# A change to a kernel

A Trainium2 kernel in raw Bass. Each change is traced through the code before it is run; then its result is given, and at the end why.

## The inputs

From the reference program:

~~~python
D_MODEL = 1024
BATCH = 1
SEQ = 256
DEPTH = 2
HEAD_DIM = 64
MOBA_HEADS = 8
MOBA_BLOCK = 256
MOBA_TOPK = 3
MOBA_Q_CHUNK = 32
FOX_HEADS = 8
FOX_Q_BLOCK = 128
POOL_WINDOWS = (2, 4, 8, 16)
POOL_GROUP = 128
POOL_WIDTH = POOL_GROUP * len(POOL_WINDOWS)
MEM_HEADS = 4
MEM_HEAD_DIM = 128
MEM_LEN = 256
ROPE_THETA = 500000.0
ROT_DIM = HEAD_DIM // 4
N_BRANCH = 4
BRANCH_WIDTH = 512
D_FF = 2816
RMS_EPS = 1e-6
NEG_INF = -1e30
MOBA_WIDTH = MOBA_HEADS * HEAD_DIM
FOX_WIDTH = FOX_HEADS * HEAD_DIM
MEM_WIDTH = MEM_HEADS * MEM_HEAD_DIM
IN_SIZES = (3 * MOBA_WIDTH, 3 * FOX_WIDTH, FOX_HEADS, POOL_WIDTH, MEM_WIDTH, N_BRANCH * D_MODEL)
IN_SPLITS = tuple(sum(IN_SIZES[:i + 1]) for i in range(len(IN_SIZES) - 1))
D_IN = sum(IN_SIZES)
kernel_name = 'hybrid_moba_pool_fox_memory_macaron'
_drawn_inputs = setup_inputs
def setup_inputs(seed: int = 0) -> dict:
    key = jax.random.key(seed)
    ks = jax.random.split(key, 26)
    f32 = jnp.float32
    def dense(k, shape, fan_in):
        return jax.random.normal(k, shape, f32) * (fan_in ** -0.5)
    def gain(k, shape):
        return 1.0 + 0.05 * jax.random.normal(k, shape, f32)
    x = jax.random.normal(ks[0], (BATCH, SEQ, D_MODEL), f32)
    mem = jax.random.normal(ks[1], (BATCH, MEM_LEN, D_MODEL), f32)
    offsets = jax.random.randint(ks[2], (BATCH, 1), 0, 1024, dtype=jnp.int32)
    positions = offsets + jnp.arange(SEQ, dtype=jnp.int32)[None, :]
    L = DEPTH
    return {
        'x': x,
        'mem': mem,
        'positions': positions,
        'norm_ffn1': gain(ks[3], (L, D_MODEL)),
        'w_ffn1_in': dense(ks[4], (L, D_MODEL, 2 * D_FF), D_MODEL),
        'w_ffn1_out': dense(ks[5], (L, D_FF, D_MODEL), D_FF),
        'norm_mix': gain(ks[6], (L, D_MODEL)),
        'w_in': dense(ks[7], (L, D_MODEL, D_IN), D_MODEL),
        'b_forget': jax.random.uniform(ks[8], (L, FOX_HEADS), f32, 1.0, 5.0),
        'moba_q_gain': gain(ks[9], (L, HEAD_DIM)),
        'moba_k_gain': gain(ks[10], (L, HEAD_DIM)),
        'fox_q_gain': gain(ks[11], (L, HEAD_DIM)),
        'fox_k_gain': gain(ks[12], (L, HEAD_DIM)),
        'norm_mem': gain(ks[13], (L, D_MODEL)),
        'w_mem_kv': dense(ks[14], (L, D_MODEL, 2 * MEM_WIDTH), D_MODEL),
        'mem_q_gain': gain(ks[15], (L, MEM_HEAD_DIM)),
        'mem_k_gain': gain(ks[16], (L, MEM_HEAD_DIM)),
        'pool_mix': dense(ks[17], (L, len(POOL_WINDOWS), POOL_GROUP, POOL_GROUP), POOL_GROUP),
        'pool_scale': gain(ks[18], (L, POOL_WIDTH)),
        'w_branch': dense(ks[19], (L, N_BRANCH, BRANCH_WIDTH, D_MODEL), BRANCH_WIDTH),
        'w_out': dense(ks[20], (L, D_MODEL, D_MODEL), D_MODEL),
        'norm_ffn2': gain(ks[21], (L, D_MODEL)),
        'w_ffn2_in': dense(ks[22], (L, D_MODEL, 2 * D_FF), D_MODEL),
        'w_ffn2_out': dense(ks[23], (L, D_FF, D_MODEL), D_FF),
    }
def setup_inputs(seed=0):
    import zlib
    import numpy as np
    out = dict(_drawn_inputs(seed))
    spreads = {}
    factors = {'moba_q_gain': 8.0,
     'moba_k_gain': 8.0,
     'fox_q_gain': 5.616,
     'fox_k_gain': 6.667,
     'norm_mem': 8.0,
     'mem_q_gain': 8.0,
     'mem_k_gain': 8.0}
    for name, (base, spread) in spreads.items():
        noise = np.random.default_rng([zlib.crc32(name.encode()), seed]).standard_normal(out[name].shape)
        drawn = base * np.exp(spread * noise) if base else spread * noise
        out[name] = __import__('jax').numpy.asarray(drawn.astype(out[name].dtype))
    for name, factor in factors.items():
        out[name] = (out[name] * factor).astype(out[name].dtype)
    return out
~~~

## The kernel

This version passes the check below. Parts that the changes do not touch are left out, as marked.

~~~python
from contextlib import ExitStack
import numpy as np
import concourse.bass as bass
from concourse import mybir
F32 = mybir.dt.float32
F32R = mybir.dt.float32r
I32 = mybir.dt.int32
U16 = mybir.dt.uint16
ACT = mybir.ActivationFunctionType
ALU = mybir.AluOpType
AX = mybir.AxisListType
P = 128
DEPTH, SEQ, DM, DFF = 2, 256, 1024, 2816
# ... lines 14 to 18 left out
BW, BC = 512, 4
# ... lines 20 to 34 left out
def _blocks():
    b = 1
    def block(kind, arg=None, halves=2):
# ... lines 38 to 45 left out
    block("gate", (1, 0))
    block("y", (1, 0), 1)
    block("qa")
    block("gate", (1, 1))
# ... lines 50 to 53 left out
    block("gate", (3, 0))
    block("y", (3, 0), 1)
    block("kc")
    block("gate", (3, 1))
    block("y", (3, 1), 1)
    block("vc")
    for n in (0, 2):
        for dh in range(2):
            block("gate", (n, dh))
        for dh in range(2):
            block("y", (n, dh), 1)
    for j in range(KC // 2):
        MIX.append(("out", j, None, 0))
_blocks()
FFN2_0 = MIX0 + len(MIX)
STEPS = FFN2_0 + FFN_STEPS
UNITS = 2 * STEPS
assert STEPS % RAW == 0 and UNITS % SLOTS == 0
BLOCK_KIND, BLOCK_OF = {}, {}
for kind, arg, b, half in MIX:
    if b is not None:
        BLOCK_KIND[b] = kind
        BLOCK_OF[kind, arg] = b
BY_ACT = ("mk", "mv", "va", "vc", "pu", "gate")
def taken_before(b):
    by_act = BLOCK_KIND[b] in BY_ACT
    return by_act, sum((kind in BY_ACT) == by_act for i, kind in BLOCK_KIND.items() if i <= b)
def release(kind, arg=None):
    return taken_before(BLOCK_OF[kind, arg])[1]
def _step_of(kind, arg=None, half=0):
    return MIX0 + next(i for i, s in enumerate(MIX) if s[0] == kind and s[1] == arg and s[3] == half)
START, MIDDLE, EARLY, END = range(4)
TASKS = {}
def _plan(stage, arg, step, pe=END, act=END, dve=END):
    for engine, slot in (("PE", pe), ("ACT", act), ("DVE", dve)):
        TASKS.setdefault((engine, step, slot), []).append((stage, arg))
_plan("norm", None, _step_of("mk", None, 1))
_plan("mk", None, _step_of("mv", None, 1), act=START)
for levels, slot in (((1, 2), MIDDLE), ((3,), EARLY)):
    TASKS.setdefault(("DVE", _step_of("va"), slot), []).append(("doubled", levels))
TASKS.setdefault(("DVE", _step_of("va"), EARLY), []).append(("pooled", None))
TASKS.setdefault(("ACT", _step_of("va", None, 1), EARLY), []).append(("pooled", None))
TASKS.setdefault(("DVE", _step_of("qm"), START), []).append(("pooled_lo", None))
for engine, step, slot, branch in (
        ("DVE", _step_of("gate", (1, 0)), START, 0),
        ("PE", _step_of("gate", (1, 0), 1), END, 0), ("ACT", _step_of("gate", (1, 0), 1), END, 0),
        ("PE", _step_of("qc", None, 1), END, 1), ("DVE", _step_of("qc", None, 1), START, 1),
        ("ACT", _step_of("y", (3, 1)), MIDDLE, 2), ("DVE", _step_of("vc", None, 1), START, 2)):
    TASKS.setdefault((engine, step, slot), []).append(("qkT", branch))
ROWS_BEHIND = {_step_of("qm", None, 1): 0, _step_of("qc"): 1, _step_of("gate", (3, 1), 1): 2, _step_of("gate", (0, 0), 1): 3}
TASKS.setdefault(("ACT", _step_of("y", (1, 1)), END), []).append(("forget", None))
TASKS.setdefault(("DVE", _step_of("ka"), MIDDLE), []).append(("forget", None))
TASKS.setdefault(("DVE", _step_of("vc"), MIDDLE), []).append(("causal", 0))
TASKS.setdefault(("DVE", _step_of("vc", None, 1), START), []).append(("causal", 1))
# ... lines 108 to 114 stand in the diff
    (1, _step_of("gate", (1, 1), 1), _step_of("y", (1, 1)), None, _step_of("qc")),
    (2, _step_of("gate", (3, 0)), _step_of("gate", (3, 0), 1), _step_of("y", (3, 0)), _step_of("gate", (3, 1), 1)),
    (3, _step_of("kc", None, 1), _step_of("gate", (3, 1)), _step_of("gate", (3, 1), 1), _step_of("gate", (0, 0), 1)),
    (4, _step_of("gate", (0, 0)), _step_of("gate", (0, 0), 1), _step_of("gate", (0, 1)), _step_of("y", (0, 1))),
    (5, _step_of("gate", (0, 1), 1), _step_of("y", (0, 0)), _step_of("gate", (2, 0)), _step_of("gate", (2, 1), 1)),
]:
    TASKS.setdefault(("PE", scores, END if g == 1 else MIDDLE), []).append(("scores", g))
    if g != 2:
        TASKS.setdefault(("DVE", scores, END if g == 1 else START), []).append(("scores", g))
    _plan("exps", g, exps, act=START)
    _plan("share", g, exps, dve=START)
    if g in BY_PLANES:
        TASKS.setdefault(("ACT", planes, START if g == 5 else EARLY), []).append(("planes", g))
    _plan("values", g, summed, pe=MIDDLE if g in (2, 3, 5) else END, act=MIDDLE if g == 2 else START if g == 5 else EARLY,
          dve=START if g in (1, 2, 5) else EARLY)
SPLITS = ["pooled", "mixed", "o0", "o1", "o2", "z0", "z1"]
TURNED = ["z0", "z1"]
NORMED = ["mk", "qm", "qa", "ka", "qc", "kc"]
MEM, MOBA, FOX = range(3)
class Tally:
    def __init__(self, sem, per_layer, credit=0):
        self.sem, self.per_layer, self.credit = sem, per_layer, credit
    def at(self, layer, count):
        return layer * self.per_layer + (self.credit + count)
def build(nc, x_d, mem_d, w1i_d, w1o_d, win_d, wkv_d, pmix_d, wbr_d, wout_d, w2i_d, w2o_d,
          gains_d, pos_d, const_d, freq_d, out_d):
    ctx = ExitStack()
    with ctx:
        def sb(name, shape, dt=F32, scope=ctx):
            return scope.enter_context(nc.sbuf_tensor(name, shape, dt))
        const = sb("const", [P, P + SEQ])
        ident = const[:, 0:P]
        mask = const[:, P:P + SEQ]
        growth = sb("growth", [P, 4, WINDOWS[-1]])
        freq = sb("freq", [P, 8])
        NORM_AT, POOL_AT, HEAD_AT, FORGET_AT, MOBA_AT, N_GAINS = 0, 32, 36, 40, 41, 169
        MEMORY_AT = NORM_AT + 3 * KC
        gains = sb("gains", [P, DEPTH + 1, N_GAINS])
        pos_i = sb("pos_i", [P, NT], I32)
        pos_f = sb("pos_f", [P, NT])
        ang = sb("ang", [P, NT, 8])
        turns = sb("turns", [P, NT, 8])
        absang = sb("absang", [P, NT, 8])
        cosv = sb("cosv", [P, NT, 8])
        sinv = sb("sinv", [P, NT, 8])
        ss = sb("ss", [P, NT, 2])
# ... lines 161 to 187 left out
        gate = sb("gate", [P, 2, NT, BW])
        xn = gate[:, :, :, :].rearrange("p a t c -> p a (t c)")
        silu, prod = gate[:, 0], gate[:, 1]
# ... lines 191 to 199 left out
        mem_planes = gate[:, :, :, :].rearrange("p a t c -> p (a t c)").bitcast(U16).rearrange("p (h t c) -> p h t c", h=2, t=NT)
# ... lines 201 to 209 left out
        psum = ctx.enter_context(nc.psum_tensor("psum", [P, 8, 512], F32))
        bank = [psum[:, i, :] for i in range(8)]
        def tally(name, per_layer, credit=0):
            return Tally(ctx.enter_context(nc.semaphore(name)), per_layer, credit)
# ... lines 214 to 225 left out
        stored = ctx.enter_context(nc.semaphore("stored"))
        raw_ready = [tally(f"raw_ready{i}", 16 * STEPS // RAW) for i in range(RAW)]
        hi_done = tally("hi_done", UNITS)
        lo_done = tally("lo_done", UNITS, 2 * RAW)
        used = tally("used", UNITS, SLOTS)
        mem_loaded = [ctx.enter_context(nc.semaphore(f"mem_loaded{t}")) for t in range(NT)]
        ident_ready = ctx.enter_context(nc.semaphore("ident_ready"))
        gains_loaded = ctx.enter_context(nc.semaphore("gains_loaded"))
        mem_squares = ctx.enter_context(nc.semaphore("mem_squares"))
        mem_rows = ctx.enter_context(nc.semaphore("mem_rows"))
        mem_planes_ready = ctx.enter_context(nc.semaphore("mem_planes_ready"))
        mem_planes_turned = ctx.enter_context(nc.semaphore("mem_planes_turned"))
        memN_ready = ctx.enter_context(nc.semaphore("memN_ready"))
        memh_hi = tally("memh_hi", 4)
        memh_ready = tally("memh_ready", 4)
        ang_ready = ctx.enter_context(nc.semaphore("ang_ready"))
        trig_done = ctx.enter_context(nc.semaphore("trig_done"))
        x_ready = tally("x_ready", 12)
        sumsq = tally("sumsq", 12)
        rs_ready = tally("rs_ready", 2)
        xn_first = tally("xn_first", 2)
        xn_second = tally("xn_second", 2)
        xnT = tally("xnT", 4)
        x_turned = tally("x_turned", 8)
        roots_ready = tally("roots_ready", 2)
        h_hi = tally("h_hi", 12)
        h_ready = tally("h_ready", 12)
        silu_done = tally("silu_done", 2 * GROUPS)
        prod_done = tally("prod_done", 2 * GROUPS)
        prod_planes = tally("prod_planes", 2 * GROUPS)
        prod_turned = tally("prod_turned", 2 * 16 * GROUPS)
        prodT_ready = tally("prodT_ready", 2 * GROUPS)
        tail_ready = [tally(f"tail_ready{half}", 2 * 16) for half in range(2)]
        act_hi_done = tally("act_hi_done", 2 * GROUPS)
        act_ready = tally("act_ready", 2 * GROUPS)
        rows0_ready = tally("rows0_ready", 1)
        cells_ready = tally("cells_ready", 6)
        taken_act = tally("taken_act", sum(k in BY_ACT for k in BLOCK_KIND.values()))
        taken_dve = tally("taken_dve", sum(k not in BY_ACT for k in BLOCK_KIND.values()))
        norm_mk = tally("norm_mk", 1)
        rotated = tally("rotated", 2)
        squares = tally("squares", 2 * len(NORMED))
        qkT_ps = tally("qkT_ps", 2)
        qT_ready = [tally(f"qT_ready{br}", 1) for br in range(3)]
        kT_ready = [tally(f"kT_ready{br}", 1) for br in range(3)]
        rows_planes = tally("rows_planes", 4)
        rows_turned = tally("rows_turned", 16 * 4)
        rows_merged = tally("rows_merged", 4)
        scores_ready = tally("scores_ready", 6)
        max_ready = tally("max_ready", 6)
        probs_ready = tally("probs_ready", 6)
        planes_ready = tally("planes_ready", len(BY_DMA))
        planes_turned = tally("planes_turned", 16 * len(BY_DMA))
        pT_merged = tally("pT_merged", len(BY_DMA))
        head_planes = tally("head_planes", len(BY_PLANES))
        head_turned = tally("head_turned", 32 * len(BY_PLANES))
        head_merged = tally("head_merged", len(BY_PLANES))
        pv_ready = tally("pv_ready", 6)
        exp_done = tally("exp_done", 6)
        fna_ready = tally("fna_ready", 1)
        fe_done = tally("fe_done", 1)
        fl_done = tally("fl_done", 1)
        negc_ready = tally("negc_ready", 1)
        negc_stored = tally("negc_stored", 16)
        forget_loaded = tally("forget_loaded", 32)
        forget_ready = tally("forget_ready", NT)
        growth_ready = ctx.enter_context(nc.semaphore("growth_ready"))
        pooled_ready = tally("pooled_ready", 2)
        split_ps = tally("split_ps", 2 * len(TURNED))
        split_hi = tally("split_hi", 2 * len(SPLITS))
        split_lo = tally("split_lo", 2 * len(SPLITS))
        vlink = ctx.enter_context(nc.semaphore("vlink"))
        def unit_words(step, k):
            n = UNITW
            if MIX0 <= step < FFN2_0:
                n = {"f": KC * NH // 2, "mixing": BW // 2}.get(MIX[step - MIX0][0], UNITW)
            words = raw[:, step % RAW, k * n:(k + 1) * n]
            return step, words if n != KC * NH // 2 else words.rearrange("p (k c) -> p k c", k=KC // 2), n
        def unit_slot(part, step, k):
            return ring[part][:, (2 * step + k) % SLOTS, :]
        def forget_weights(step, k):
            return ring[0][:, (2 * step + k) % SLOTS, 0:KC // 2 * GATE_ROW].rearrange("p (k c) -> p k c", k=KC // 2)
        def unit_out(part, step, k):
            if MIX0 <= step < FFN2_0 and MIX[step - MIX0][0] == "f":
                return forget_weights(step, k)[:, :, part * LO_ROW:part * LO_ROW + NH]
            return unit_slot(part, step, k)[:, 0:unit_words(step, k)[2]]
        def x_there(engine, L, which, t, half):
            if (L, which) == (0, 0):
                for part in (2,) if half else (0, 1):
                    engine.wait_ge(x_loaded[part], 16)
            else:
                layer, phase = (L, 1) if which else (L - 1, 2)
                engine.wait_ge(x_ready.sem, x_ready.at(layer, 4 * phase + 2 * half + t + 1))
        def later(L, step):
            return (L, step) if step < STEPS else (L + 1, step - STEPS)
        def plane_words(g):
            return NT * 512
        KMEM_ROWS, QA_ROWS, QC_ROWS, KC_ROWS = range(4)
        def row_planes(job):
# ... lines 325 to 332 left out
        def first_bank(kc):
            at = kc // 4 * SEQ
            return bank[4 + kc % 4][:, at:at + SEQ]
        def group_width(i):
            return min(GROUP, DFF - GROUP * i)
        def group_banks(L, which, q):
# ... lines 339 to 344 left out
            return [bank[at] for at in pair]
# ... lines 346 to 367 left out
        def _(sp):
# ... lines 369 to 426 left out
            for L in range(DEPTH):
                ffn_loads(L, 0, FFN1_0, w1i_d, w1o_d)
                for i, (kind, arg, b, half) in enumerate(MIX):
# ... lines 430 to 449 left out
                    else:
                        at = {"qa": 0, "ka": BW, "va": 2 * BW, "qc": 3 * BW, "kc": 4 * BW, "vc": 5 * BW,
                              "pu": IN_POOL, "qm": IN_MEMQ}.get(kind)
                        if kind == "gate":
# ... lines 454 to 461 left out
                    if m in PLANES_BEHIND:
                        g = PLANES_BEHIND[m]
# ... lines 464 to 480 left out
        def _(pe):
# ... lines 482 to 490 left out
            def norm_transposes(L, banks):
                for t in range(NT):
                    for kc in range(KC):
# ... lines 494 to 499 left out
                        mm = pe.transpose(bank[banks + kc // 2][:, at:at + P], xn[:, t, kc * P:(kc + 1) * P], ident)
                        if t == NT - 1 and kc % 2:
                            mm.then_inc(xnT.sem, 1)
            def turn(L, which, half):
                for t in range(NT):
                    x_there(pe, L, which, t, half)
                for kc in range(4 * half, 4 * half + 4):
                    for t in range(NT):
                        at = (kc % 2) * SEQ + t * P
                        mm = pe.transpose(bank[kc // 2][:, at:at + P], x[:, t, kc * P:(kc + 1) * P], ident)
# ... lines 510 to 568 left out
            def rows(L, steps, acts, first, last, turning=None, final_cells=False):
                units = [(step, k) for step in steps for k in range(2)]
                def product(t, u, halves=(0, 1), parts=((0, 0), (1, 0), (0, 1))):
# ... lines 572 to 574 left out
                    for (ap, wp) in parts:
                        for half in halves:
                            mm = pe.matmul(bank[4 + 2 * t + half][:, :], a[ap], w[wp][:, half * 512:(half + 1) * 512],
# ... lines 578 to 610 left out
                            for u in range(len(units)):
                                mm = product(1, u, (half,))
                            mm.then_inc(cells_ready.sem, 1)
                        return
                    for u in range(len(units)):
                        product(1, u).then_inc(used.sem, 1)
            def feed_forward(L, which, base):
                hidden(L, which, base)
                for r in range(FC // 2 - 1):
                    last = r == FC // 2 - 2
                    n = 4 if last else 2
                    pe.wait_ge(act_ready.sem, act_ready.at(L, GROUPS * which + (2 * r + n - 1) // 4 + 1))
                    rows(L, [base + FC + r + i for i in range(n // 2)], [[a[:, 2 * r + k, :] for k in range(n)] for a in (act_hi, act_lo)],
                         r == 0, last, (lambda: turn(L + 1, 0, 0)) if last and which and L + 1 < DEPTH else None,
                         (L, which) == (DEPTH - 1, 1))
            def heads(L, g):
                br = g // 2
                return br, qkT_buf[:, br % 2], 2 * (g % 2)
            def attended(L, count):
                name, half = ("o0", "o1", "o2")[(count - 1) // 2], (count - 1) % 2
                pe.wait_ge(split_lo.sem, split_lo.at(L, 2 * SPLITS.index(name) + half + 1))
            def task(L, stage, arg):
                if stage == "norm":
                    norm_transposes(L, 4)
                elif stage == "qkT":
                    if arg == MOBA:
                        pe.wait_ge(rotated.sem, rotated.at(L, 2))
                    if arg == MEM:
                        pe.wait_ge(split_lo.sem, split_lo.at(L, 2 * SPLITS.index("mixed") + 2))
                    else:
                        attended(L, 2 * arg)
                    pe.wait_ge(taken_dve.sem, taken_dve.at(L, release({MEM: "qm", MOBA: "ka"}[arg])))
                    i = 0 if arg == MEM else 1
                    for c in range(BC):
                        for t in range(NT):
                            at = (c % 2) * SEQ + t * P
                            mm = pe.transpose(bank[4 + 2 * i + c // 2][:, at:at + P], qk[:, i, t, c * P:(c + 1) * P], ident)
                    mm.then_inc(qkT_ps.sem, 1)
                elif stage == "scores":
                    br, buf, c0 = heads(L, arg)
                    pe.wait_ge(qT_ready[br].sem, qT_ready[br].at(L, 1))
                    pe.wait_ge(kT_ready[br].sem, kT_ready[br].at(L, 1))
                    if arg >= 2:
                        attended(L, max(2, arg - 1))
                    if arg:
                        pe.wait_ge(max_ready.sem, max_ready.at(L, arg))
                        pe.wait_ge(exp_done.sem, exp_done.at(L, arg))
# ... lines 658 to 664 stand in the diff
                        for j in range(2):
                            for t in range(NT):
                                mm = pe.matmul(bank[4 + t][:, j * SEQ:(j + 1) * SEQ], buf[:, 0, c0 + j, t * P:(t + 1) * P],
                                               buf[:, 1, c0 + j, :], start=True, stop=True)
                    mm.then_inc(scores_ready.sem, 1)
                elif stage == "values":
                    br, buf, c0 = heads(L, arg)
                    if arg in BY_DMA:
# ... lines 673 to 679 stand in the diff
                    for j in range(2):
                        if br != MEM:
                            h = 2 * (c0 + j)
                            outs = [bank[7][HD * odd:HD * odd + HD, j * SEQ:(j + 1) * SEQ] for odd in range(2)]
                            keys = [(pT[:, 0:2, at * P:(at + 1) * P], pT[:, 2, at * P:(at + 1) * P]) for at in (2 * j, 2 * j + 1)]
                            for odd in range(2):
                                pe.matmul(outs[odd], vals[:, br, 0, (h + odd) * HD:(h + odd + 1) * HD], keys[odd][0],
                                          start=True, stop=False)
                            for odd in range(2):
                                mm = pe.matmul(outs[odd][:, P:SEQ], vals[:, br, 1, (h + odd) * HD:(h + odd + 1) * HD],
                                               keys[odd][1], start=False, stop=True)
                        else:
                            h = c0 + j
                            for kt in range(2):
                                at = 2 * j + kt
                                mm = pe.matmul(bank[7][:, j * SEQ:(j + 1) * SEQ], vals[:, MEM, kt, h * MHD:(h + 1) * MHD],
                                               pT[:, 0:2, at * P:(at + 1) * P], start=kt == 0, stop=kt == 1)
                    mm.then_inc(pv_ready.sem, 1)
                elif stage == "zT":
                    pe.wait_ge(taken_dve.sem, taken_dve.at(L, release("y", (2, arg))))
                    first = 4 if arg == 0 else 0
                    src = z[:, :, arg * BW:(arg + 1) * BW]
                    for c in range(BC):
                        for t in range(NT):
                            at = (c % 2) * SEQ + t * P
                            mm = pe.transpose(bank[first + c // 2][:, at:at + P], src[:, t, c * P:(c + 1) * P], ident)
                        if c % 2:
                            mm.then_inc(split_ps.sem, 1)
            def tasks(L, s, slot):
                for stage, targ in TASKS.get(("PE", s, slot), ()):
                    task(L, stage, targ)
            def dense(L, s, kind, arg, b, half):
                    if b is not None and b >= 3 and half == 0:
                        by_act, count = taken_before(b - 2)
                        sig = taken_act if by_act else taken_dve
                        pe.wait_ge(sig.sem, sig.at(L, count))
                    if kind == "y":
                        pe.wait_ge(split_lo.sem, split_lo.at(L, 2 * SPLITS.index({1: "mixed", 3: "o0", 0: "o1", 2: "o2"}[arg[0]]) + 2))
                        acts = brT[{1: 0, 3: 1, 0: 0, 2: 1}[arg[0]]]
                    elif kind in ("mk", "mv"):
                        acts = memhT
                    else:
                        acts = hT
                    if kind == "f":
                        for kc in range(KC):
                            if kc % 4 == 0:
                                wait_unit(L, 2 * s + kc // 4)
                            mm = pe.matmul(bank[2 * (b % 2)][0:GATE_ROW, :], forget_weights(s, kc // 4)[:, kc % 4, :], hT_both[:, kc, :, :],
# ... lines 728 to 730 left out
                    elif kind == "pu":
                        for k in range(2):
# ... lines 733 to 735 left out
                            for kc in (first, first + 1):
                                for g in range(4):
                                    if kc == 0:
                                        pe.wait_ge(h_ready.sem, h_ready.at(L, 4 + g + 1))
                                    pe.matmul(bank[4 + g][:, :], w[0][:, kc - first, g, :], hT_both[:, kc, :, :], start=kc == 0, stop=False)
                            wait_unit(L, 2 * s + k)
                            for kc in (first, first + 1):
                                for g in range(4):
                                    mm = pe.matmul(bank[4 + g][:, 0:SEQ], w[1][:, kc - first, g, :], hT[0][:, kc, :],
                                                   start=False, stop=kc == KC - 1)
                            mm.then_inc(used.sem, 1)
                    elif kind == "mixing":
                        pe.wait_ge(split_lo.sem, split_lo.at(L, 2 * SPLITS.index("pooled") + 2))
                        for g in range(4):
# ... lines 750 to 752 left out
                            mm = three(bank[6 + g // 2][:, (g % 2) * SEQ:(g % 2 + 1) * SEQ],
# ... lines 754 to 764 left out
                    else:
                        nk = BC if kind == "y" else KC
                        for k in range(2):
# ... lines 768 to 772 left out
                            outs = [bank[2 * (b % 2) + t][:, :] for t in range(NT)]
# ... lines 774 to 792 left out
            for _ in range(8):
                pe.matmul(bank[3][:, 0:P], kmem[:, 0, 0:P], kmem[:, 0, 0:P], start=True, stop=True)
            pe.wait_ge(ident_ready, 1)
            turn_first(0)
            for _ in range(3):
                pe.matmul(bank[3][:, 0:P], kmem[:, 0, 0:P], kmem[:, 0, 0:P], start=True, stop=True)
# ... lines 799 to 812 left out
        def banks_of(s):
            b = MIX[s - MIX0][2]
            return [bank[2 * (b % 2) + t] for t in range(NT)]
# ... lines 816 to 818 left out
        def _(act):
# ... lines 820 to 843 left out
            def norm_hi(L, banks):
                for b in range(4):
                    act.wait_ge(xnT.sem, xnT.at(L, b + 1))
                    for kc in (2 * b, 2 * b + 1):
                        last = act.activation(hT[0][:, kc, :], bank[banks + b][:, (kc % 2) * SEQ:(kc % 2 + 1) * SEQ], ACT.Copy,
                                              scale=gain(L, NORM_AT + KC + kc))
                    last.then_inc(h_hi.sem, 1)
            def turned_hi(L, which, b):
                act.wait_ge(x_turned.sem, x_turned.at(L, 4 * which + b + 1))
                for kc in (2 * b, 2 * b + 1):
                    last = act.activation(hT[0][:, kc, :], bank[b][:, (kc % 2) * SEQ:(kc % 2 + 1) * SEQ], ACT.Copy,
# ... lines 855 to 938 left out
            def split(L, name):
                dst, first, factor = split_target(name)
                at = 2 * TURNED.index(name)
                for b in range(2):
                    act.wait_ge(split_ps.sem, split_ps.at(L, at + b + 1))
                    act.activation(dst[0][:, 2 * b:2 * b + 2, :], bank[first + b][:, :].rearrange("p (c t) -> p c t", c=2), ACT.Copy,
                                   scale=factor).then_inc(split_hi.sem, 1)
            def task(L, stage, arg):
# ... lines 947 to 952 left out
                elif stage == "qkT":
                    if arg == MEM:
                        act.wait_ge(qkT_ps.sem, qkT_ps.at(L, 1))
                        for b in range(2):
                            last = act.activation(qkT_buf[:, MEM % 2, 0, 2 * b:2 * b + 2, :],
                                                  bank[4 + b][:, :].rearrange("p (c t) -> p c t", c=2), ACT.Copy,
# ... lines 959 to 964 left out
                elif stage == "exps":
                    act.wait_ge(max_ready.sem, max_ready.at(L, arg + 1))
# ... lines 967 to 973 left out
                    else:
                        if arg:
                            act.wait_ge(planes_ready.sem, planes_ready.at(L, arg))
                        for i in range(2):
                            for t in range(NT):
                                last = act.activation(probs[:, t * 512 + i * SEQ:t * 512 + (i + 1) * SEQ],
                                                      bank[4 + t][:, i * SEQ:(i + 1) * SEQ], ACT.Exp,
# ... lines 981 to 994 left out
                elif stage == "values":
                    act.wait_ge(pv_ready.sem, pv_ready.at(L, arg + 1))
                    act.activation(attended_parts(arg)[0], bank[7][:, :].rearrange("p (c t) -> p c t", c=2), ACT.Copy)\
# ... lines 998 to 1005 left out
            def serve(L, s, kind, arg, half):
                if kind == "mixing":
                    for b in range(2):
                        act.wait_ge(used.sem, used.at(L, 2 * s + b + 1))
                        for g in (2 * b, 2 * b + 1):
                            last = act.activation(brT[0][0][:, g, :], bank[6 + b][:, (g % 2) * SEQ:(g % 2 + 1) * SEQ], ACT.Copy,
                                                  scale=gain(L, POOL_AT + g))
                        last.then_inc(split_hi.sem, 1)
                elif half == 1 and kind != "out":
                    act.wait_ge(used.sem, used.at(L, 2 * s + 2))
                    banks = banks_of(s)
                    if kind == "gate":
# ... lines 1018 to 1020 left out
                        for t in range(NT):
                            last = act.activation(gate[:, idx % 2, t, :], banks[t][:, :], ACT.Tanh, scale=0.5)
                        last.then_inc(taken_act.sem, 1)
                    elif kind == "pu":
                        act.activation(pool_in[:, :, :], psum[:, 4:8, SEQ:2 * SEQ], ACT.Copy).then_inc(taken_act.sem, 1)
# ... lines 1026 to 1084 left out
        def _(pool):
# ... lines 1086 to 1152 left out
            def merged(L, g):
                at = BY_PLANES.index(g)
                pool.wait_ge(head_turned.sem, head_turned.at(L, 32 * (at + 1)))
                for h in range(2):
                    blocks = planes_out(g)[h].rearrange("p (odd q s) -> p odd q s", odd=2, q=6)
                    for b, block_of in ((0, slice(0, 2)), (1, slice(2, 6, 2)), (2, slice(3, 6, 2))):
                        words = pT[:, b, :].bitcast(U16).rearrange("p (j odd s h) -> p h odd j s", j=2, odd=2, h=2)
# ... lines 1160 to 1187 left out
        def _(dve):
# ... lines 1189 to 1198 left out
            def newton(r, m, n):
                link(dve.tensor_scalar(r.bitcast(I32), m.bitcast(I32), -0.5, 1597463007.0, ALU.mult, ALU.add))
                for _ in range(3):
                    link(dve.scalar_tensor_tensor(ra[:, 0:n], r, -0.5, r, ALU.mult, ALU.mult))
                    link(dve.tensor_tensor(rb[:, 0:n], ra[:, 0:n], m, ALU.mult))
                    link(dve.scalar_tensor_tensor(r, rb[:, 0:n], 1.5, r, ALU.add, ALU.mult))
            def newton_row(r, done):
                link(dve.tensor_scalar(r.bitcast(I32), ms[:, 0:1].bitcast(I32), -0.5, 1597463007.0 - 2.0 ** 30 - 2.0 ** 22,
                                       ALU.mult, ALU.add))
                for step in range(3):
                    link(dve.scalar_tensor_tensor(ra[:, 0:1], r, ms[:, 0:1], r, ALU.mult, ALU.mult))
                    last = dve.scalar_tensor_tensor(r, ra[:, 0:1], 1.5, r, ALU.add, ALU.mult)
# ... lines 1211 to 1213 left out
            def norm(L, t):
                dve.wait_ge(sumsq.sem, sumsq.at(L, 4 + 2 * t + 1))
                link(dve.tensor_scalar(ms[:, 0:1], ss[:, t, 0:1], -0.5 / DM, -0.5 * EPS, ALU.mult, ALU.add))
                dve.wait_ge(sumsq.sem, sumsq.at(L, 4 + 2 * t + 2))
                link(dve.scalar_tensor_tensor(ms[:, 0:1], ss[:, t, 1:2], -0.5 / DM, ms[:, 0:1], ALU.mult, ALU.add))
# ... lines 1219 to 1228 left out
            def norm_lo(L, banks):
                for b in range(4):
                    lo_pair(L, 1, b, bank[banks + b])
            def turned_lo(L, which, b):
                lo_pair(L, 2 * which, b, bank[b])
            def roots(L, which):
                dve.wait_ge(sumsq.sem, sumsq.at(L, 8 * which + 4))
                link(dve.tensor_tensor(hss[:, 0:NT], ss[:, :, 0], ss[:, :, 1], ALU.add))
                link(dve.tensor_scalar(ms[:, 0:NT], hss[:, 0:NT], 1.0 / DM, EPS, ALU.mult, ALU.add))
# ... lines 1238 to 1275 left out
            def add_cell(t, half, factor):
                xs = x[:, t, half * 512:(half + 1) * 512]
                dve.scalar_tensor_tensor(xs, bank[4 + 2 * t + half][:, :], factor, xs, ALU.mult, ALU.add).then_inc(x_ready.sem, 1)
# ... lines 1279 to 1314 left out
            def angles():
# ... lines 1316 to 1319 left out
                link(dve.tensor_scalar(turns[:, :, :], ang[:, :, :], float(1 / (2 * np.pi)), 12582912.0, ALU.mult, ALU.add))
                link(dve.tensor_scalar(turns[:, :, :], turns[:, :, :], 12582912.0, None, ALU.subtract))
                for part in TWO_PI_PARTS:
                    link(dve.scalar_tensor_tensor(ang[:, :, :], turns[:, :, :], -part, ang[:, :, :], ALU.mult, ALU.add))
                dve.tensor_scalar(ang[:, :, :], ang[:, :, :], 3.1415925, -3.1415925, ALU.min, ALU.max).then_inc(ang_ready, 1)
                dve.wait_ge(trig_done, 1)
                dve.tensor_scalar(turns[:, :, :], absang[:, :, :], -1.0, float(np.pi / 2), ALU.mult, ALU.add).then_inc(ang_ready, 1)
            def feed_forward(L, which, base):
                hidden(L, which, base)
                for r in range(FC // 2 - 2):
# ... lines 1330 to 1332 left out
                    if (L, which, r) == (0, 0, 1):
                        dve.wait_ge(mem_squares, NT)
                        link(dve.tensor_scalar(ms[:, 0:NT], mem_ss[:, :], 1.0 / DM, EPS, ALU.mult, ALU.add))
# ... lines 1336 to 1353 left out
                        dve.wait_ge(cells_ready.sem, cells_ready.at(L, 4 + half))
                        add_cell(1, half, 0.5)
            def split(L, name):
                dst, first, factor = split_target(name)
                at = 2 * SPLITS.index(name)
                for b in range(2):
                    dve.wait_ge(split_hi.sem, split_hi.at(L, at + b + 1))
                    chunks = slice(2 * b, 2 * b + 2)
                    dve.scalar_tensor_tensor(dst[1][:, chunks, :], bank[first + b][:, :].rearrange("p (c t) -> p c t", c=2), factor,
                                             dst[0][:, chunks, :].bitcast(F32), ALU.mult, ALU.subtract).then_inc(split_lo.sem, 1)
            def scored(t):
                at = SEQ * t
                return probs[:, :].rearrange("p (odd n) -> p odd n", odd=2)[:, :, at:at + SEQ * (t + 1)].rearrange("p odd (j k) -> p odd j k", j=2)
            def task(L, stage, arg):
                if stage == "norm":
                    norm_lo(L, 4)
                elif stage == "mk":
                    dve.wait_ge(squares.sem, squares.at(L, 2))
                    head_factors(L, mk_squares, MH)
                    for t in range(NT):
                        rows = kmem[:, t, :].rearrange("p (h d) -> p h d", h=MH)
                        last = dve.tensor_tensor(rows, rows, rs[:, t * MH:(t + 1) * MH, None].to_broadcast([P, MH, MHD]), ALU.mult)
                    last.then_inc(norm_mk.sem, 1)
                elif stage == "qkT":
                    if arg == MOBA:
                        dve.wait_ge(qkT_ps.sem, qkT_ps.at(L, 2))
                        for b in range(2):
                            last = dve.tensor_copy(qkT_buf[:, MOBA % 2, 1, 2 * b:2 * b + 2, :],
                                                   bank[6 + b][:, :].rearrange("p (c t) -> p c t", c=2))
                    else:
                        job, at = (KMEM_ROWS, 3) if arg == MEM else (KC_ROWS, 1)
                        dve.wait_ge(rows_merged.sem, rows_merged.at(L, job + 1))
                        columns = qkT_buf[:, arg % 2, 1]
                        last = dve.tensor_scalar(columns, columns, gain(L, HEAD_AT + at), None, ALU.mult)
                    last.then_inc(kT_ready[arg].sem, 1)
                elif stage == "scores":
                    dve.wait_ge(scores_ready.sem, scores_ready.at(L, arg + 1))
                    if arg // 2 != MEM:
                        if arg - 1 in BY_DMA:
                            dve.wait_ge(planes_ready.sem, planes_ready.at(L, BY_DMA.index(arg - 1) + 1))
                        else:
                            dve.wait_ge(head_planes.sem, head_planes.at(L, BY_PLANES.index(arg - 1) + 1))
                        if arg // 2 == MOBA:
                            adds = [mask[:, None, None, P:SEQ].to_broadcast([P, 2, 2, P]), mask[:, None, None, :].to_broadcast([P, 2, 2, SEQ])]
                        else:
                            if arg == 2 * FOX:
# ... lines 1400 to 1408 stand in the diff
                        dve.tensor_scalar(nmx[:, :], mx[:, :], -(HD ** -0.5), None, ALU.mult).then_inc(max_ready.sem, 1)
                    else:
                        for t in range(NT):
                            last = dve.tensor_reduce(mx[:, 2 * t:2 * t + 2], bank[4 + t][:, :].rearrange("p (h k) -> p h k", h=2),
                                                     axis=AX.X, op=ALU.max)
                        link(last)
                        dve.tensor_scalar(nmx[:, 0:4], mx[:, 0:4], -(MHD ** -0.5), None, ALU.mult).then_inc(max_ready.sem, 1)
                elif stage == "causal":
                    if arg == 0:
                        dve.wait_ge(forget_loaded.sem, forget_loaded.at(L, 32))
                    own_keys = forget[:, :, 2 * P * arg:2 * P * arg + P]
                    dve.tensor_tensor(own_keys, own_keys, mask[:, None, P:SEQ].to_broadcast([P, NH, P]), ALU.add)\
                        .then_inc(forget_ready.sem, 1)
                elif stage == "forget":
                    dve.wait_ge(fl_done.sem, fl_done.at(L, 1))
                    link(dve.tensor_tensor_scan(csum, fmin, fl, 0.0, ALU.add, ALU.subtract))
                    dve.tensor_scalar(negc, csum, -float(HD ** 0.5), None, ALU.mult).then_inc(negc_ready.sem, 1)
                elif stage == "share":
                    dve.wait_ge(exp_done.sem, exp_done.at(L, arg + 1))
                    n = 4 if arg // 2 == MEM else 8
                    link(dve.reciprocal(rden[:, 0:n], den[:, arg % 2, 0:n]))
                    if arg // 2 != MEM:
                        for t in range(NT):
                            shares = rden[:, 4 * t:4 * t + 4].rearrange("p (odd j) -> p odd j", odd=2)[:, :, :, None].to_broadcast([P, 2, 2, (t + 1) * P])
                            last = dve.tensor_tensor(scored(t), scored(t), shares, ALU.mult)
                    else:
                        rows_of = probs[:, 0:1024].rearrange("p (h k) -> p h k", h=4)
                        last = dve.tensor_tensor(rows_of, rows_of, rden[:, 0:4, None].to_broadcast([P, 4, SEQ]), ALU.mult)
                    last.then_inc(probs_ready.sem, 1)
                elif stage == "values":
                    at = 2 * SPLITS.index(f"o{arg // 2}") + arg % 2
                    dve.wait_ge(split_hi.sem, split_hi.at(L, at + 1))
                    hi_part, lo_part = attended_parts(arg)
                    dve.tensor_tensor(lo_part, bank[7][:, :].rearrange("p (c t) -> p c t", c=2), hi_part.bitcast(F32), ALU.subtract)\
                        .then_inc(split_lo.sem, 1)
                elif stage == "doubled":
                    for level in arg:
                        doubled(level)
                elif stage == "pooled":
                    if L == 0:
                        dve.wait_ge(growth_ready, 1)
                    for i in range(2):
                        starts = sums_of[i][:, i::2, 0:WINDOWS[-1]]
                        last = dve.tensor_tensor(starts, starts, growth[:, i::2, :], ALU.mult)
                    link(last)
                    for i in range(2):
# ... lines 1455 to 1467 left out
            def doubled(level):
# ... lines 1469 to 1472 left out
                link(dve.tensor_tensor(dst[:, level:, shift:], src[:, level:, shift:], src[:, level:, 0:SEQ - shift], ALU.add))
            def head_factors(L, squared, heads, between=None):
                link(dve.tensor_reduce(hss[:, 0:NT * heads].rearrange("p (t h) -> p t h", t=NT),
                                          squared[:, :, :].rearrange("p t (h d) -> p t h d", h=heads), axis=AX.X, op=ALU.add))
# ... lines 1477 to 1479 left out
                link(dve.tensor_scalar(ms[:, 0:n], hss[:, 0:n], heads / BW, EPS, ALU.mult, ALU.add))
                newton(rs[:, 0:n], ms[:, 0:n], n)
            def serve(L, s, kind, arg, half, before_rotary=None):
                if kind == "f":
                    dve.wait_ge(used.sem, used.at(L, 2 * s + 2))
                    sums = banks_of(s)[0]
                    link(dve.tensor_scalar(fz, sums[0:NH, SEQ:2 * SEQ], gains[0:NH, L, FORGET_AT:FORGET_AT + 1], None, ALU.add))
                    link(dve.tensor_tensor(fz, sums[LO_ROW:LO_ROW + NH, 0:SEQ], fz, ALU.add))
                    dve.tensor_tensor(fz, sums[0:NH, 0:SEQ], fz, ALU.add).then_inc(taken_dve.sem, 1)
# ... lines 1489 to 1491 left out
                elif kind == "pu" and half == 1:
                    dve.wait_ge(taken_act.sem, taken_act.at(L, release("pu")))
                    dve.wait_ge(used.sem, used.at(L, 2 * s + 2))
                    link(dve.tensor_tensor(pool_in[:, :, :], psum[:, 4:8, 0:SEQ], pool_in[:, :, :], ALU.add))
                    doubled(0)
                elif kind == "mixing":
                    at = 2 * SPLITS.index("mixed")
                    for b in range(2):
                        dve.wait_ge(split_hi.sem, split_hi.at(L, at + b + 1))
                        for g in (2 * b, 2 * b + 1):
                            last = dve.scalar_tensor_tensor(brT[0][1][:, g, :], bank[6 + b][:, (g % 2) * SEQ:(g % 2 + 1) * SEQ],
# ... lines 1503 to 1505 left out
                elif kind == "y":
                    n, dh = arg
                    idx = GATES.index(arg)
                    dve.wait_ge(taken_act.sem, taken_act.at(L, release("gate", arg)))
# ... lines 1510 to 1512 left out
                    gs = [gate[:, idx % 2, t, :] for t in range(NT)]
                    for t in range(NT):
                        last = dve.scalar_tensor_tensor(zs[t] if idx < 2 else gs[t], gs[t], 1.0, banks[t][:, :], ALU.add, ALU.mult)
                    if idx >= 2:
                        link(last)
                        for t in range(NT):
                            last = dve.tensor_tensor(zs[t], zs[t], gs[t], ALU.add)
                    last.then_inc(taken_dve.sem, 1)
                elif half == 1 and kind in NORMED and kind != "mk":
# ... lines 1522 to 1531 left out
                    if kind in ("qa", "ka"):
# ... lines 1533 to 1547 left out
                        dve.tensor_tensor(halves[1], rot[:, 2], rot[:, 3], ALU.add).then_inc(rotated.sem, 1)
# ... lines 1549 to 1651 left out
~~~

## The check

Each version is built for the chip and then run in the instruction-level simulator with its race detector on. The run must end, and the outputs must be finite and agree with the reference within bounds. A version can fail by a data race, a semaphore race, a deadlock, NaN or inf, wrong values, a read of memory that it has not written, or a refusal by the build. The simulator fills memory that was never written with NaN and refuses most reads of bytes that still belong to an earlier tile. The race detector takes semaphore waits and drains, with what follows from them, as order. Queue order serves between TensorE's matmuls and transposes, except in the row-tile case below; on another engine it does not order a compute instruction's write after an earlier compute instruction's read, whatever the distance. It also counts as data races, when nothing orders them, two engines on one PSUM bank and 32-partition quadrant, reads included; two matmuls from different row tiles of one tiling mode into one bank and quadrant; and two Pool instructions in which different Q7 cores both read or both write the same 16 partitions, the cores being counted from each operand's start partition. A wait on an engine's compute instruction covers its earlier compute instructions. Most reads of SBUF or PSUM bytes last written under another tensor's name are refused, padding included.

## Change 1, to the kernel above

~~~diff
--- before.py
+++ after.py
@@ -108,7 +108,7 @@
 _plan("zT", 0, _step_of("y", (2, 1)), pe=MIDDLE, act=MIDDLE, dve=START)
 _plan("zT", 1, _step_of("out", 0))
 BY_DMA, BY_PLANES = (0, 1), (2, 3, 4, 5)
-PLANES_BEHIND = {_step_of("y", (3, 1)): 2, _step_of("gate", (0, 1)): 3, _step_of("gate", (2, 0), 1): 4, _step_of("y", (2, 1)): 5}
+PLANES_BEHIND = {_step_of("y", (3, 1)): 2, _step_of("gate", (0, 1)): 3, _step_of("gate", (2, 0), 1): 4, _step_of("y", (2, 0)): 5}
 TURNED_BEHIND = dict(zip([_step_of("ka"), _step_of("gate", (3, 0), 1)], BY_DMA))
 for g, scores, exps, planes, summed in [
     (0, _step_of("y", (1, 0)), _step_of("qa"), None, _step_of("gate", (1, 1), 1)),
@@ -658,7 +658,7 @@
                     if br != MEM:
                         for j, odd, t in ((0, 0, 0), (0, 1, 1), (1, 0, 0), (1, 1, 1), (0, 0, 1), (0, 1, 0), (1, 0, 1), (1, 1, 0)):
                             rows_of = slice(HD * odd, HD * odd + HD)
-                            out = bank[5 + 2 * odd][:, j * P:(j + 1) * P] if t == 0 else bank[4 + 2 * odd][:, j * SEQ:(j + 1) * SEQ]
+                            out = bank[5][:, (2 * odd + j) * P:(2 * odd + j + 1) * P] if t == 0 else bank[4 + 2 * odd][:, j * SEQ:(j + 1) * SEQ]
                             mm = pe.matmul(out, buf[rows_of, 0, c0 + j, t * P:(t + 1) * P], buf[rows_of, 1, c0 + j, 0:(t + 1) * P],
                                            start=True, stop=True)
                     else:
@@ -673,7 +673,6 @@
                         pe.wait_ge(pT_merged.sem, pT_merged.at(L, BY_DMA.index(arg) + 1))
                     else:
                         pe.wait_ge(head_merged.sem, head_merged.at(L, BY_PLANES.index(arg) + 1))
-                        pe.wait_ge(max_ready.sem, max_ready.at(L, min(arg + 2, 6)))
                     if arg:
                         attended(L, arg)
                     pe.wait_ge(taken_act.sem, taken_act.at(L, release({MEM: "mv", MOBA: "va", FOX: "vc"}[br])))
@@ -1400,9 +1399,10 @@
                                 dve.wait_ge(forget_ready.sem, forget_ready.at(L, NT))
                             h = 4 * (arg - 2 * FOX)
                             adds = [forget[:, h:h + 4, keys].rearrange("p (j odd) k -> p odd j k", odd=2) for keys in (slice(0, P), slice(P, P + SEQ))]
+                        sums = [bank[5][:, :].rearrange("p (odd j k) -> p odd j k", odd=2, j=2),
+                                psum[:, 4:7:2, :].rearrange("p odd (j k) -> p odd j k", j=2)]
                         for t, add in enumerate(adds):
-                            last = dve.tensor_tensor(scored(t), psum[:, 5 - t:8 - t:2, 0:SEQ * (t + 1)].rearrange("p odd (j k) -> p odd j k", j=2),
-                                                     add, ALU.add)
+                            last = dve.tensor_tensor(scored(t), sums[t], add, ALU.add)
                         link(last)
                         dve.tensor_reduce(mx[:, 0:4].rearrange("p (odd j) -> p odd j", odd=2), scored(0), axis=AX.X, op=ALU.max)
                         link(dve.tensor_reduce(mx[:, 4:8].rearrange("p (odd j) -> p odd j", odd=2), scored(1), axis=AX.X, op=ALU.max))
~~~

### Trace

1. The hunks, in order.
 - `PLANES_BEHIND`: group 5's entry moves from step `y (2,1)` to `y (2,0)`; it steers the sync queue.
 - `scores` on PE: for `t == 0` the output goes from `bank[5 + 2 * odd]`, columns `j*P`, to `bank[5]`, columns `(2*odd+j)*P`.
 - `values` on PE: the wait on `max_ready` at `min(arg + 2, 6)` goes, for groups 2 to 5.
 - `scores` on DVE: the reads become `sums[0]` (all of bank 5) and `sums[1]` (banks 4 and 6).

2. Plane transfer of group 5. The tail of the mix sequence is gate (2,0), gate (2,1), y (2,0), y (2,1), then `out`. ACT's `planes` task for group 5 sits at `gate (2,0)` START. The sync engine now stops one step earlier in its own order, with the loads for gate (2,0) and gate (2,1) already issued before it. Could a cycle form? ACT needs the exps at `y (0,0)` and its share, all on earlier steps whose loads precede y (2,0). The consumer, `values` 5, is at `gate (2,1), 1`, before y (2,0) on PE; yet it wants the transfer that sync issues at its y (2,0) step. Sync runs ahead on loads, so that step need not wait for PE to finish gate (2,1), provided raw-slot run-ahead permits; the old place was later still, so the move loosens that dependence. Lines 464 to 480 are left out, but no printed line closes a cycle.

3. Columns of the new output. For odd, j = (0,0), (0,1), (1,0), (1,1) the columns are 0-127, 128-255, 256-383, 384-511: 512 fp32, exactly one 2 KiB bank. DVE's `"p (odd j k) -> p odd j k", odd=2, j=2` gives k = 128 and reads odd at stride 256, j at stride 128. That agrees with the writer. `sums[1]` is `psum[:, 4:7:2, :]`, banks 4 and 6, with k = 256, as t = 1 writes. Both match the shape of `scored(t)`, [P, 2, 2, 128] and [P, 2, 2, 256]. One PSUM input per instruction, with the mask or forget in SBUF: legal for VectorE. Values agree.

4. Does clearing by `start=True` hurt in a shared bank? Each matmul is its own group with `start=True, stop=True`; the Trainium skill's PSUM page says that only written-bits are cleared, not data. Nothing accumulates in bank 5, so the columns survive.

5. The removed wait. Formerly scores of odd = 1 at t = 0 lay in bank 7, which `values` also writes, so `max_ready` kept `values` g behind DVE's read of scores g+1. Now scores touch banks 4, 5, 6 for non-MEM groups and 4, 5 for MEM. Bank 7's previous `values` is covered by `attended(L, arg)`, which waits for DVE's `split_lo` after its read of bank 7, itself after ACT's `split_hi`. The bank 7 hazard with scores is gone.

6. Which PE rows do the score matmuls use? `rows_of = slice(HD * odd, HD * odd + HD)` with HD 64: odd = 0 contracts partitions 0-63, odd = 1 contracts 64-127. These are two row tiles of the 64-row mode. Output partitions are 0-127 for both, hence all four quadrants. By hand through the loop (j, odd, t):
 - (0,0,0): row tile 0, bank 5, columns 0-127.
 - (0,1,1): row tile 64, bank 6.
 - (1,0,0): row tile 0, bank 5, columns 128-255.
 - (1,1,1): row tile 64, bank 6.
 - (0,0,1): row tile 0, bank 4.
 - (0,1,0): row tile 64, bank 5, columns 256-383.
 - (1,0,1): row tile 0, bank 4.
 - (1,1,0): row tile 64, bank 5, columns 384-511.

 In the old code bank 5 and 4 belonged to row tile 0 only, 7 and 6 to row tile 64 only.

7. Does anything order (1,0,0) before (0,1,0)? No wait stands inside the loop; the only increment is `scores_ready` after the last. Disjoint columns do not help: the skill's PSUM page says that different row tiles may not access one bank at the same time, that software must keep them apart, and that overlap raises a collision or gives wrong sums. Matmuls between them, (1,1,1) and (0,0,1), give no semaphore order across tiles. The check excludes row tiles from queue order and names this pair as a race.

8. Weighing: the first non-MEM score group in layer 0 issues this pair on every run, without any dependence on timing. The other hunks show no earlier fault. The forecast is a data race on PSUM bank 5 between the two row tiles.

Verdict before the run: it fails with a data race (chance of passing: 5 in 100).

### Result

The version failed with a data race.

~~~text
PsumBankConflict: PSUM bank conflict (core 0): PE WRITE(psum) and the earlier PE WRITE(psum) both use PSUM bank 5, partitions 0-31, and nothing orders them: the earlier instruction is PE instruction #1446 and engine PE is only synchronized with PE instructions through #1431. PSUM collision: two Tensor Engine matmuls from different row tiles (stationary operands at SBUF partitions 0 and 64, tiling mode 64x128) write the same PSUM bank quadrant (partitions 0-127 and 0-127) without ordering. The PE array runs different row tiles of one tiling mode concurrently; on trn2 this is NRT error 1004 (PSUM_COLLISION) at 4 or more fp32 columns per matmul and silently wrong sums at 1-2 columns.
Prior Instruction I-2409 :  PE Matmult out=[dt.float32@psum_set+2688:[[4096, 128], [1, 128]]] in=[dt.float32@qkT_set+3328:[[4096, 64], [1, 128]], dt.float32@qkT_set+2304:[[4096, 64], [1, 128]]] start_tensor_calc=True stop_tensor_calc=True tile_size=(64, 128) tile_position=(0, 0) 
Current Instruction I-2412 :  PE Matmult out=[dt.float32@psum_set+2816:[[4096, 128], [1, 128]]] in=[dt.float32@qkT_set+265216:[[4096, 64], [1, 128]], dt.float32@qkT_set+264192:[[4096, 64], [1, 128]]] start_tensor_calc=True stop_tensor_calc=True tile_size=(64, 128) tile_position=(64, 0) 
~~~

## Trying a fix

Steps 6 and 7 found it: earlier I-2409 (column 128, tile row 0) is `(1,0,0)`; current I-2412 (column 256, row 64) is `(0,1,0)`. Three full banks cannot separate two tiles needing 768 columns each; a completion wait inside the loop keeps bank 7 free.

~~~diff
--- before.py
+++ after.py
@@ -273,4 +273,5 @@
         rows_merged = tally("rows_merged", 4)
         scores_ready = tally("scores_ready", 6)
+        first_tile = tally("first_tile", 4)
         max_ready = tally("max_ready", 6)
         probs_ready = tally("probs_ready", 6)
@@ -660,6 +661,10 @@
                             rows_of = slice(HD * odd, HD * odd + HD)
                             out = bank[5][:, (2 * odd + j) * P:(2 * odd + j + 1) * P] if t == 0 else bank[4 + 2 * odd][:, j * SEQ:(j + 1) * SEQ]
+                            if (j, odd, t) == (0, 1, 0):
+                                pe.wait_ge(first_tile.sem, first_tile.at(L, arg - 1))
                             mm = pe.matmul(out, buf[rows_of, 0, c0 + j, t * P:(t + 1) * P], buf[rows_of, 1, c0 + j, 0:(t + 1) * P],
                                            start=True, stop=True)
+                            if (j, odd, t) == (1, 0, 0):
+                                mm.then_inc(first_tile.sem, 1)
                     else:
                         for j in range(2):
~~~

`(1,0,0)` signals after both row-0 writes to bank 5, and `(0,1,0)` waits before either row-64 write. Groups 2 to 5 count 1 to 4 per layer, so `arg - 1` fits; the signal precedes its wait in PE order, so it cannot deadlock. The next group already waits for DVE. The remaining risks are one more semaphore and the earlier group 5 transfer, which rests on left-out sync and ACT lines; both seem moderate. Chance of passing: 85 in 100.

The patched version passed the check.

The run confirms the cure: with `first_tile` the two row tiles are ordered in bank 5, and both the removed `max_ready` wait and the earlier group 5 transfer pass alongside, neither tested alone; no chip ran it. It gives up any overlap of `(0,1,0)` with `(1,0,0)`, and holds `(1,0,1)` behind the wait although bank 4 is not shared; the loop order could move that matmul ahead.

## Why change 1 failed

The deciding rule stands in the message, and the Trainium skill's PSUM page agrees: different row tiles may not access one bank at once, and software must separate them. Before the change each row tile had banks of its own: 5 and 4 for odd = 0, 7 and 6 for odd = 1. A chip can be harmed if the two overlap in time: that page and the message give error 1004 at 4 or more fp32 columns, and these matmuls have 128.

The trace in hindsight. Steps 6 and 7 decided it and hold.

Step 2 rested on left-out lines (464 to 480, and the raw-slot run-ahead). The patched version keeps `PLANES_BEHIND` at `y (2,0)`, so that doubt is settled for the simulator.

The patched version keeps the new columns of step 3 and passes without the `max_ready` wait of step 5. Step 5 leaves out that `qkT` of MOBA also uses bank 7; the wait on `kT_ready` in `scores` puts DVE's copy out of it before `values` 2.

To carry over. When a change packs matmul outputs into fewer PSUM banks, list the start partition of each stationary operand. Matmuls from two row tiles of one tiling mode into one bank and quadrant need an explicit order, even with disjoint columns and on one queue.
